# A change to a kernel

A Trainium2 kernel in Tile. Each change is traced through the code before it is run; then its result is given, and at the end why.

## The inputs

From the reference program:

~~~python
D_MODEL = 1024
BATCH = 1
SEQ = 512
DEPTH = 2
N_META = 16
CHUNK = 64
EPS = 1e-6
HG_HEADS = 4
HG_DIM = 128
HG_WIDTH = HG_HEADS * HG_DIM
RET_HEADS = 4
RET_DK = 32
RET_DV = 64
RET_QK_WIDTH = RET_HEADS * RET_DK
RET_V_WIDTH = RET_HEADS * RET_DV
ROPE_BASE = 10000.0
LRU_WIDTH = 256
LRU_BLOCKS = 4
LRU_BLOCK = LRU_WIDTH // LRU_BLOCKS
LRU_CONV = 4
LRU_C = 8.0
D_MIX = HG_WIDTH + RET_V_WIDTH + LRU_WIDTH
IN_SIZES = (HG_WIDTH, HG_WIDTH, HG_WIDTH, HG_WIDTH,
            RET_QK_WIDTH, RET_QK_WIDTH, RET_V_WIDTH, RET_V_WIDTH,
            LRU_WIDTH, LRU_WIDTH)
IN_COLS = sum(IN_SIZES)
IN_SPLITS = tuple(int(s) for s in np.cumsum(IN_SIZES)[:-1])
D_FF = 2816
FFN_CONV = 3
kernel_name = "hymba_hgrn2_retention_rglru_convffn"
_drawn_inputs = setup_inputs
def setup_inputs(seed: int = 0) -> dict:
    key = jax.random.key(seed)
    ks = jax.random.split(key, 24)
    f32 = jnp.float32
    def nrm(k, shape, scale):
        return scale * jax.random.normal(k, shape, f32)
    a_c = jax.random.uniform(ks[10], (DEPTH, LRU_WIDTH), f32, 0.9, 0.999)
    s = a_c ** (1.0 / LRU_C)
    return {
        "x": nrm(ks[0], (BATCH, SEQ, D_MODEL), 1.0),
        "meta_tokens": nrm(ks[1], (N_META, D_MODEL), 1.0),
        "norm_mix_g": 1.0 + nrm(ks[2], (DEPTH, D_MODEL), 0.02),
        "w_in": nrm(ks[3], (DEPTH, D_MODEL, IN_COLS), D_MODEL ** -0.5),
        "hg_lb_logits": nrm(ks[4], (DEPTH, HG_WIDTH), 0.1),
        "hg_norm_g": 1.0 + nrm(ks[5], (DEPTH, HG_DIM), 0.02),
        "ret_norm_g": 1.0 + nrm(ks[6], (DEPTH, RET_DV), 0.02),
        "lru_conv_w": nrm(ks[7], (DEPTH, LRU_CONV, LRU_WIDTH), LRU_CONV ** -0.5),
        "lru_conv_b": nrm(ks[8], (DEPTH, LRU_WIDTH), 0.01),
        "lru_gate_a_w": nrm(ks[9], (DEPTH, LRU_BLOCKS, LRU_BLOCK, LRU_BLOCK), LRU_BLOCK ** -0.5),
        "lru_gate_a_b": nrm(ks[11], (DEPTH, LRU_WIDTH), 0.01),
        "lru_gate_i_w": nrm(ks[12], (DEPTH, LRU_BLOCKS, LRU_BLOCK, LRU_BLOCK), LRU_BLOCK ** -0.5),
        "lru_gate_i_b": nrm(ks[13], (DEPTH, LRU_WIDTH), 0.01),
        "lru_lambda": jnp.log(s) - jnp.log1p(-s),
        "w_out": nrm(ks[14], (DEPTH, D_MIX, D_MODEL), D_MIX ** -0.5),
        "norm_ffn_g": 1.0 + nrm(ks[15], (DEPTH, D_MODEL), 0.02),
        "ffn_w_up": nrm(ks[16], (DEPTH, D_MODEL, 2 * D_FF), D_MODEL ** -0.5),
        "ffn_conv_w": nrm(ks[17], (DEPTH, FFN_CONV, 2 * D_FF), FFN_CONV ** -0.5),
        "ffn_conv_b": nrm(ks[18], (DEPTH, 2 * D_FF), 0.01),
        "ffn_w_down": nrm(ks[19], (DEPTH, D_FF, D_MODEL), D_FF ** -0.5),
        "final_norm_g": 1.0 + nrm(ks[20], (D_MODEL,), 0.02),
    }
def setup_inputs(seed=0):
    import zlib
    import numpy as np
    out = dict(_drawn_inputs(seed))
    spreads = {}
    factors = {'hg_lb_logits': 8.0,
     'hg_norm_g': 4.603,
     'ret_norm_g': 6.436,
     'lru_gate_a_b': 64.0,
     'lru_gate_i_b': 64.0,
     'norm_ffn_g': 2.734,
     'ffn_conv_b': 5.629,
     'final_norm_g': 8.699,
     'lru_conv_b': 5.655}
    for name, (base, spread) in spreads.items():
        noise = np.random.default_rng([zlib.crc32(name.encode()), seed]).standard_normal(out[name].shape)
        drawn = base * np.exp(spread * noise) if base else spread * noise
        out[name] = __import__('jax').numpy.asarray(drawn.astype(out[name].dtype))
    for name, factor in factors.items():
        out[name] = (out[name] * factor).astype(out[name].dtype)
    return out
~~~

## The kernel

This version passes the check below. Parts that the changes do not touch are left out, as marked.

~~~python
import math
from contextlib import ExitStack, nullcontext
import numpy as np
import concourse.bass as bass
import concourse.tile as tile
from concourse import mybir
from concourse._compat import with_exitstack
F32 = mybir.dt.float32
F32R = mybir.dt.float32r
I32 = mybir.dt.int32
AF = mybir.ActivationFunctionType
ALU = mybir.AluOpType
AX = mybir.AxisListType
PSUM = bass.MemoryType.PSUM
P = 128
D = 1024
KD = D // P
SEQ = 512
META = 16
T = SEQ + META
TP = 560
CH = 112
NCH = 5
DEPTH = 2
HH = 4
EPS = 1e-6
NIN = 26
NFF = 22
GROUPS = ((0, 4), (4, 8), (8, 12), (12, 16), (16, 22))
SUMS = {1: (0, 1, 2, 3)}
FAST = range(4, 22)
DOWNS = ((), (2, 2, 2, 2), (2, 2, 2, 2), (2, 2, 2, 2), (2, 2, 1, 1, 1, 1))
TM = 7
Q0 = 12
MAXH = 2
TB = 10
HN = 264
LRU_WAIT = 15.8
NORM_WAIT = 4.36
URGENT = {'h': 400, 'r': 400, 'n': 400, 'f': 400}
RET_WAIT = 0.2
LEVEL_WAIT = 2.8
W_BT = 1.13
W_ST = 2.46
W_PV = 1.8
W_QX = 0.88
W_VC = 0.97
W_KT = 1.04
W_NH = 4.74
W_RN = 6.55
W_DIA = 1.58
W_VT = 0.11
H_WAIT = 1.21
B_WAIT = 6.31
ORDER = 'x0 h0 h2 x1 h1 r y0 y1 h3 g0 s0 s1 g1 g2 g3'
ORDER1 = 'x0 h0 h2 x1 h1 r y0 y1 h3 g0 s0 s1 g1 g2 g3'
W_NB = 0.9
W_NA = 2.8
N0_WAIT = 1.3
NWARM = 13
NWARM2 = 4
NWARM3 = 4
CON_WAIT = 14.0
JOINT = 2
RW = CH + CH // 2
K_M1, K_M2, K_M4A, K_M4B, K_M8, K_M16A, K_M16B, NMK = 0, 56, 112, 168, 224, 280, 328, 376
HALVES = ((0, 264), (264, 264))
M_HQ, M_HF, M_HI, M_HG, M_RQ, M_RK, M_RV, M_RG, M_LX, M_LY = 0, 4, 8, 12, 16, 17, 18, 20, 22, 24
C_GMIX, C_GFFN, C_GFIN = 0, 8, 16
C_HGG, C_RETG = 24, 25
C_CW, C_CB, C_BA, C_BI = 26, 34, 36, 38
C_FW = 40
C_FB = C_FW + 3 * 2 * NFF
NPAR = C_FB + 2 * NFF
X_B11, X_B21, X_B22, X_T1, X_T2, X_T3, X_T4 = range(7)
C_LAM, C_LB = 0, 2 * DEPTH
NPRE = C_LB + 4 * DEPTH
K_ID, K_CEN, K_DIAG, K_CAUS, K_KVM, K_HEAD, K_G112 = 0, 128, 256, 368, 480, 736, 740
NKON = 742
@with_exitstack
def hybrid_trunk_kernel(ctx, tc, x, w_in, w_out, w_up, w_down, par, pre_in, lru_w, kon, msk, rope, out):
    nc = tc.nc
    V, S, G, PE = nc.vector, nc.scalar, nc.gpsimd, nc.tensor
    const = ctx.enter_context(tc.tile_pool(name="const", bufs=1))
    wpool = ctx.enter_context(tc.tile_pool(name="wpool", bufs=4))
    tpool = ctx.enter_context(tc.tile_pool(name="tpool", bufs=1))
    ps_mm = ctx.enter_context(tc.tile_pool(name="ps_mm", bufs=4, space=PSUM))
    ps_mx = ctx.enter_context(tc.tile_pool(name="ps_mx", bufs=4, space=PSUM))
    uid = [0]
    def nm(s):
        uid[0] += 1
        return f"{s}_{uid[0]}"
    def big(tag="t", bufs=None, shape=(P, TP), dt=F32):
        if tag == "t":
            return own(tag, n_t[0], shape, dt)
        return tpool.tile(list(shape), dt, tag=tag, name=nm(tag), bufs=bufs)
    n_t = [TB]
    phase = [None]
    def own(tag, bufs, shape, dt=F32):
        return phase[0].tile(list(shape), dt, tag=tag, name=nm(tag), bufs=bufs)
    def half(tag="hs", bufs=4):
        return tpool.tile([P, 264], F32, tag=tag, name=nm(tag), bufs=bufs)
    clk = [0.0]
    live = []
    queued = []
    done = set()
    def mm(o, a, b, start=True, stop=True, **kw):
        PE.matmul(o, a, b, start=start, stop=stop, **kw)
        n = 1
        for d in b.shape[1:]:
            n *= d
        clk[0] += (n / 2400 + 0.003) if b.dtype == F32R else (4 * max(n, 64) / 2400 + 0.006)
    def tr(o, a, n=P):
        PE.transpose(o, a, ident[0:n, 0:n])
        clk[0] += 0.22
    def launch(key, gen, wait):
        queued.append([gen, clk[0] + wait, key])
    def tick():
        heads = sum(1 for m in live if m[2][0] == "h")
        for m in list(queued):
            if m[2][0] == "h":
                if heads >= MAXH:
                    continue
                heads += 1
            queued.remove(m)
            live.append(m)
        for m in list(live):
            if clk[0] >= m[1]:
                try:
                    with tc.high_priority(URGENT[m[2][0]]) if m[2][0] in URGENT else nullcontext():
                        d = next(m[0])
                    m[1] = d + clk[0]
                except StopIteration:
                    live.remove(m)
                    done.add(m[2])
    def finish(key):
        while key not in done:
            clk[0] += 0.3
            tick()
    def mx():
        return ps_mx.tile([P, 512], F32, tag="mx", name=nm("mx"))
    hT = const.tile([P, KD, T], F32, tag="hT", name="hT")
    xh = const.tile([P, KD, T], F32R, tag="xh", name="xh")
    xl = const.tile([P, KD, T], F32R, tag="xl", name="xl")
    kc = const.tile([P, NKON], F32, tag="kc", name="kc")
    mk = const.tile([P, NMK], I32, tag="mk", name="mk")
    pr = [const.tile([P, NPAR], F32, tag=f"pr{l}", name=f"pr{l}") for l in range(DEPTH)]
    gw = [const.tile([P, 4, P], F32, tag=f"gw{l}", name=f"gw{l}") for l in range(DEPTH)]
    pre = const.tile([P, NPRE], F32, tag="pre", name="pre")
    mean0 = const.tile([P, 1], F32, tag="mean0", name="mean0")
    ones = const.tile([P, P], F32, tag="ones", name="ones")
    eps = const.tile([P, 1], F32, tag="eps", name="eps")
    one = const.tile([P, 1], F32, tag="one", name="one")
    neg = const.tile([P, 1], F32, tag="neg", name="neg")
    lbt = const.tile([P, 3, HH], F32, tag="lbt", name="lbt")
    lru_c = [const.tile([P, 2], F32, tag=f"lc{l}", name=f"lc{l}") for l in range(DEPTH)]
    ident = kc[:, K_ID:K_ID + P]
    m_cen = kc[:, K_CEN:K_CEN + P]
    m_diag = kc[0:CH, K_DIAG:K_DIAG + CH]
    m_caus = kc[0:CH, K_CAUS:K_CAUS + CH]
    m_kv = kc[:, K_KVM:K_KVM + 256]
    m_head = kc[:, K_HEAD:K_HEAD + 4]
    g112 = kc[:, K_G112:K_G112 + 1]
    raw_src, items = [], []
    group = {"r": [M_RK, M_RQ, M_RV, M_RV + 1]}
    for h in range(HH):
        group[f"h{h}"], group[f"g{h}"] = [M_HF + h, M_HQ + h, M_HI + h], [M_HG + h]
    for j in range(2):
        group[f"x{j}"], group[f"y{j}"], group[f"s{j}"] = [M_LX + j], [M_LY + j], [M_RG + j]
    orders = [[m for k in o.split() for m in group[k]] for o in (ORDER, ORDER1)]
    def plain(src, kn, ring="raw"):
        raw_src.append((src, kn, ring))
        items.append(("p" if ring == "raw" else "q", len(raw_src) - 1, kn))
    for l in range(DEPTH):
        for m in orders[l]:
            plain(w_in[l, m], KD)
        for m in range(KD):
            plain(w_out[l, m], KD)
        for g, (k0, k1) in enumerate(GROUPS):
            rows = iter(range(KD))
            for i, j in enumerate(range(k0, k1)):
                down = [next(rows) for _ in range(DOWNS[g][i] if g else 0)]
                if j in FAST:
                    raw_src.extend((w_up[l, r], KD, "raw") for r in (j, NFF + j))
                    ri = len(raw_src) - 2
                    items.extend((k, ri, KD) for k in "ab")
                    for q, m in enumerate(down):
                        plain(w_down[l, m, :, slice(*GROUPS[g - 1]), :], 4, "rd")
                        if q == 0:
                            items.append(("c", ri, KD))
# ... lines 191 to 200 left out
    def fetch(upto):
        while n_raw[0] <= min(upto, len(raw_src) - 1):
            i = n_raw[0]
            src, kn, ring = raw_src[i]
            if ring == "raw":
                r = wpool.tile([P, KD * P], F32, tag="raw", name=nm("raw"), bufs=3)
            else:
                r = own("rd", 2, (P, 4 * P))
            nc.sync.dma_start(r[:, 0:kn * P].rearrange("p (k c) -> p k c", c=P), src)
            raws[i] = (r, kn)
            n_raw[0] += 1
    def wtiles():
        return (wpool.tile([P, KD * P], F32R, tag="wh", name=nm("wh")),
                wpool.tile([P, KD * P], F32R, tag="wl", name=nm("wl")))
    def cut_in_two(src, n, c=None, by_dma=False):
        wh, wl = wtiles()
        h, l_, = wh[:, 0:n], wl[:, 0:n]
        if c is not None:
            h, l_ = (v.rearrange("p (a c) -> p a c", c=c) for v in (h, l_))
        split(src, h, l_, by_dma)
        return wh, wl
    def prep(upto):
        while n_prep[0] <= min(upto, len(items) - 1):
# ... lines 224 to 235 left out
            else:
# ... lines 237 to 243 left out
                else:
                    s = own("ss", 2, (P, 4 * HN))
                    p0, p1 = (s[:, o * hn:(o + 1) * hn].rearrange("p (a c) -> p a c", c=P) for o in range(2))
                    if kind == "b":
# ... lines 248 to 255 left out
            n_prep[0] += 1
    def product(w, xs, t0, n, ks, ps, first, last):
        wh, wl = w
        for a, k in enumerate(ks):
            hi, lo = xs[k](t0, n)
            c = slice(k * P, (k + 1) * P)
            mm(ps[:, 0:n], wh[:, c], hi, start=(first and a == 0), stop=False)
            mm(ps[:, 0:n], wh[:, c], lo, start=False, stop=False)
            mm(ps[:, 0:n], wl[:, c], hi, start=False, stop=(last and a == len(ks) - 1))
            if a % 2 == 1:
                tick()
    def run_units(todo, xs, halves, ks=None, first=0, last=0, between=None, late=0, joint=0):
        n = len(todo)
        ks = list(range(len(xs))) if ks is None else ks
        blocks = []
        i = 0
        while i < n:
            if i == 0 and first:
                b = min(first, n)
            elif last and i == n - last:
                b = last
            else:
                b = 1
            blocks.append(range(i, i + b))
            i += b
        for blk in blocks:
            ws = {}
            for hi_, (t0, cn) in enumerate(halves):
                split_k = late if (late and blk[0] == 0 and hi_ == 0) else 0
                held = {}
                if joint and blk[0] == 0:
                    t0, cn = halves[hi_]
                    for u in blk[:joint]:
                        if u not in ws:
                            ws[u] = take()
                        held[u] = ps_mm.tile([P, 512], F32, tag="mm", name=nm("mm"))
                    for a, k in enumerate(ks):
                        for u in held:
                            product(ws[u], xs, t0, cn, [k], held[u], a == 0, a == len(ks) - 1)
                        tick()
                    for u in held:
                        todo[u][1](hi_, t0, cn, held[u])
                for u in blk:
                    if u in held:
                        continue
                    if u not in ws:
                        ws[u] = take()
                    if len(todo[u]) > 3:
                        t0, cn = todo[u][3][hi_]
                    ps = ps_mm.tile([P, 512], F32, tag="mm", name=nm("mm"))
                    if split_k:
                        held[u] = ps
                        product(ws[u], xs, t0, cn, ks[:-split_k], ps, True, False)
                        continue
                    product(ws[u], xs, t0, cn, ks, ps, True, True)
                    if todo[u][0] is not None:
                        finish(todo[u][0])
                    todo[u][1](hi_, t0, cn, ps)
                for u in held if split_k else ():
                    product(ws[u], xs, t0, cn, ks[-split_k:], held[u], False, True)
                    todo[u][1](hi_, t0, cn, held[u])
                if len(blk) > 1 and between is not None:
                    between(blk, hi_)
            for u in blk:
                if todo[u][2] is not None:
                    todo[u][2]()
    def take():
        i = n_pop[0]
        n_pop[0] += 1
        prep(i + 3)
        return ready.pop(i)
    def pair_products(xs, kp, n, evac, between):
        def q(v, x, ps, first):
            for a in range(kp):
                hi, lo = xs(a, x)
                mm(ps[:, 0:n], v[0](a), hi, start=(first and a == 0), stop=False, skip_group_check=True)
                mm(ps[:, 0:n], v[0](a), lo, start=False, stop=False, skip_group_check=True)
                mm(ps[:, 0:n], v[1](a), hi, start=False, stop=(a == kp - 1), skip_group_check=True)
                tick()
        def part(w, o):
            return tuple((lambda a, t=t: t[:, (o + a) * P:(o + a + 1) * P]) for t in w)
        def rows(w, which):
            return tuple((lambda a, t=t: t[:, (2 * a + which) * P:(2 * a + which + 1) * P]) for t in w)
        ba, bb, bc = mx(), *(ps_mm.tile([P, 512], F32, tag="mm", name=nm("mm")) for _ in range(2))
# ... lines 340 to 346 left out
        evac("q5", bb)
        q(part(w, kp), X_T2, ba, False)
        evac("u", ba)
        between(0)
        w = take()
        q(part(w, 0), X_B22, bb, False)
        evac("c12", bb)
        q(part(w, kp), X_T3, ba, False)
        evac("v", ba)
        between(1)
        q(part(take(), 0), X_T4, ba, False)
        evac("c21", ba)
    def split(src, hi, lo, by_dma=False):
        S.copy(hi, src)
        if by_dma:
            S.activation(lo, src, AF.Copy, scale=-1.0)
            G.dma_start(lo, src, accum_op=ALU.add)
        else:
            V.tensor_tensor(lo, src, hi.bitcast(F32), op=ALU.subtract)
    accs = {}
    def norm_sq(k, t0, n, apart=False):
        if k == 0 or apart and k == KD - 1:
            a = half("acc", 3) if k == 0 else half("hs")
            accs.setdefault(t0, []).append(a)
            S.activation(a[:, 0:n], hT[:, k, t0:t0 + n], AF.Square)
            return
        a = accs[t0][0]
        sq = half("hs")
        S.activation(sq[:, 0:n], hT[:, k, t0:t0 + n], AF.Square)
        V.tensor_tensor(a[:, 0:n], a[:, 0:n], sq[:, 0:n], op=ALU.add)
    def warm(n):
        if n:
            ps = mx()
            for _ in range(n):
                PE.matmul(ps[:, 0:P], ones, ones, start=True, stop=True)
    def rstd(terms, n):
# ... lines 383 to 385 left out
        for a, t in enumerate(terms):
            for i in range(m):
                mm(ps[0:w, 8 * i + a:8 * i + a + 1], t[:, i * w:(i + 1) * w], mean0[:, 0:1])
        ss, sd, rs = (big("sm", 9, (P, 20)) for _ in range(3))
        V.tensor_reduce(ss[0:w, 0:m], ps[0:w, 0:8 * m].rearrange("p (i a) -> p i a", a=8)[:, :, 0:len(terms)],
                        axis=AX.X, op=ALU.add)
        S.activation(sd[0:w, 0:m], ss[0:w, 0:m], AF.Sqrt, bias=eps[0:w], scale=1.0)
        V.reciprocal(rs[0:w, 0:m], sd[0:w, 0:m])
        dg = half("dg", 1)
# ... lines 395 to 397 left out
    def spread(dgw, n):
        dg, w = dgw
        ps = mx()
        mm(ps[:, 0:n], ones[0:w, :], dg[0:w, 0:n])
        return ps[:, 0:n]
    def norm_rest(t0, n, emit):
        d = rstd(accs.pop(t0), n)
        yield W_NB if t0 + n == T else W_NA
        rs = spread(d, n)
        for k in range(KD):
            emit(k, rs)
    def norm_emit(l, col, t0, n, k, rs):
        y = half("hs")
        V.scalar_tensor_tensor(y[:, 0:n], hT[:, k, t0:t0 + n], pr[l][:, col + k:col + k + 1], rs,
                               op0=ALU.mult, op1=ALU.mult)
        split(y[:, 0:n], xh[:, k, t0:t0 + n], xl[:, k, t0:t0 + n])
    def norm_split(l, col, t0, n):
        yield from norm_rest(t0, n, lambda k, rs: norm_emit(l, col, t0, n, k, rs))
    def norm_later(key, f, *a):
        launch(key, f(*a), NORM_WAIT if key[2] and key[0] == 'n' else N0_WAIT)
    def whole(hi, lo):
        return lambda t0, n: (hi[:, t0:t0 + n], lo[:, t0:t0 + n])
    xs_norm = [whole(xh[:, k], xl[:, k]) for k in range(KD)]
    def pieces(t0, n):
        o, e = t0, t0 + n
        while o < e:
            c, q = divmod(o, CH)
            if q == 0 and e - o >= CH:
                k = (e - o) // CH
                yield c, k, 0, CH, o - t0
                o += k * CH
            else:
                m = min(CH - q, e - o)
                yield c, 1, q, m, o - t0
                o += m
    def hgrn_tiles(q0):
        d = {k: big() for k in ("P", "B", "A", "vT")}
        d["Q"] = own("rr", 3, (P, NCH, RW))
        G.memset(d["P"][:, T:TP], 1.0)
        G.memset(d["Q"][:, NCH - 1, T - (NCH - 1) * CH:CH], 0.0)
        if q0:
            G.memset(d["Q"][:, 0, 0:q0], 0.0)
        for k in ("B", "vT"):
            G.memset(d[k][:, T:TP], 0.0)
        return d
    def hgrn_evac(l, h, d):
        def f(i, t0, n, ps):
            S.activation(d["P"][:, t0:t0 + n], ps[:, 0:n], AF.Sigmoid)
            S.activation(d["B"][:, t0:t0 + n], ps[:, 0:n], AF.Sigmoid, scale=-1.0)
            if l > 0:
                S.activation(d["P"][:, t0:t0 + n], d["P"][:, t0:t0 + n], AF.Identity,
                             bias=lbt[:, 0, h:h + 1], scale=lbt[:, 1, h:h + 1])
        def q(i, t0, n, ps):
            sg = half("hs")
            S.activation(sg[:, 0:n], ps[:, 0:n], AF.Sigmoid)
            sc = lbt[:, 2, h:h + 1] if l > 0 else float(P ** -0.5)
            for c, k, o, m, at in pieces(t0, n):
                V.scalar_tensor_tensor(
                    d["Q"][:, c:c + k, o:o + m],
                    sg[:, at:at + k * m].rearrange("p (c t) -> p c t", t=m), sc,
                    ps[:, at:at + k * m].rearrange("p (c t) -> p c t", t=m), op0=ALU.mult, op1=ALU.mult)
        def v(i, t0, n, ps):
            S.copy(d["vT"][:, t0:t0 + n], ps[:, 0:n])
        return f, q, v
    def hgrn(l, h, d, on):
        Pf, B, rr, A, vT = d["P"], d["B"], d["Q"], d["A"], d["vT"]
        a3 = A[:, :].rearrange("p (c t) -> p c t", t=CH)
        b3 = B[:, :].rearrange("p (c t) -> p c t", t=CH)
        sc = own("sc", 2, (CH, NCH, CH))
        vc = own("vc", 2, (CH, NCH, P))
        bt = own("bt", 1, (CH, NCH - 1, P))
        Tb = own("tb", 2, (P, 560))
        p3 = Pf[:, :].rearrange("p (c t) -> p c t", t=CH)
        t2, t4, t8, t16, t32, t64, tot = (
            Tb[:, o * NCH:(o + n) * NCH].rearrange("p (c b) -> p c b", b=n)
            for o, n in ((0, 56), (56, 28), (84, 14), (98, 7), (105, 4), (109, 2), (111, 1)))
        def mul(o, a, b):
            V.tensor_tensor(o, a, b, op=ALU.mult)
        def blocks(x, n, hb, which):
            return (x[:, :, 0:2 * n * hb].rearrange("p c (n two h) -> p c n two h", two=2, h=hb)[:, :, :, which, :])
        def decays(t, n, which):
            return t[:, :, 0:2 * n].rearrange("p c (n two) -> p c n two", two=2)[:, :, :, which]
        def grow(x, n, hb, t, which):
            o = blocks(x, n, hb, which)
            mul(o, o, decays(t, n, 1 - which).unsqueeze(3).to_broadcast([P, NCH, n, hb]))
        def scores(w):
            pp = (mx(), mx())
            for c in range(NCH):
                mm(pp[c // 3][0:CH, (c % 3) * w:(c % 3 + 1) * w], B[:, c * CH:(c + 1) * CH], rr[:, c, 0:w])
            return [(slice(0, 3), 3, pp[0][0:CH, 0:3 * w].rearrange("p (c w) -> p c w", w=w)),
                    (slice(3, 5), 2, pp[1][0:CH, 0:2 * w].rearrange("p (c w) -> p c w", w=w))]
        def put(cs, k, src, n, hb, m):
            o = blocks(sc[:, cs, :], n, hb, 1)
            V.copy_predicated(o, mk[0:CH, m:m + n * hb].rearrange("p (n h) -> p n h", h=hb).unsqueeze(1)
                              .to_broadcast([CH, k, n, hb]), src.rearrange("p c (n h) -> p c n h", h=hb))
        mul(a3, rr[:, :, 0:CH], p3)
        S.copy(rr[:, :, CH:RW].unsqueeze(3), blocks(a3, 56, 1, 1))
        yield W_DIA
        ss = scores(RW)
        grow(b3, 56, 1, p3, 0)
        grow(a3, 56, 1, p3, 1)
        mul(t2, decays(p3, 56, 0), decays(p3, 56, 1))
        for cs, k, s_ in ss:
            mul(sc[:, cs, :], s_[:, :, 0:CH], m_diag.unsqueeze(1).to_broadcast([CH, k, CH]))
            put(cs, k, s_[:, :, CH:RW], 56, 1, K_M1)
        rr = own("rr", 3, (P, NCH, RW))
        S.copy(rr[:, :, 0:56].rearrange("p c (n h) -> p c n h", h=2), blocks(a3, 28, 2, 1))
        grow(a3, 28, 2, t2, 1)
# ... lines 506 to 518 left out
        yield LEVEL_WAIT
        ss = scores(168)
        grow(b3, 28, 2, t2, 0)
        grow(b3, 14, 4, t4, 0)
        grow(a3, 14, 4, t4, 1)
        mul(t8, decays(t4, 14, 0), decays(t4, 14, 1))
        for cs, k, s_ in ss:
            put(cs, k, s_[:, :, 0:56], 28, 2, K_M2)
            put(cs, k, s_[:, :, 56:112], 14, 4, K_M4A)
            put(cs, k, s_[:, :, 112:168], 14, 4, K_M4B)
        rr = own("rr", 3, (P, NCH, RW))
        S.copy(rr[:, :, 0:56].rearrange("p c (n h) -> p c n h", h=8), blocks(a3, 7, 8, 1))
        grow(a3, 7, 8, t8, 1)
# ... lines 532 to 536 left out
        yield LEVEL_WAIT
        ss = scores(152)
        grow(b3, 7, 8, t8, 0)
        grow(b3, 3, 16, t16, 0)
        grow(a3, 3, 16, t16, 1)
        mul(t32[:, :, 0:3], decays(t16, 3, 0), decays(t16, 3, 1))
        V.tensor_copy(t32[:, :, 3], t16[:, :, 6])
        for cs, k, s_ in ss:
            put(cs, k, s_[:, :, 0:56], 7, 8, K_M8)
            put(cs, k, s_[:, :, 56:104], 3, 16, K_M16A)
            put(cs, k, s_[:, :, 104:152], 3, 16, K_M16B)
        def part(x, lo, hi, t, i):
            mul(x[:, :, lo:hi], x[:, :, lo:hi], t[:, :, i:i + 1].to_broadcast([P, NCH, hi - lo]))
        rr = own("rr", 3, (P, NCH, RW))
        S.copy(rr[:, :, 0:32], a3[:, :, 32:64])
        S.copy(rr[:, :, 32:48], a3[:, :, 96:CH])
# ... lines 553 to 557 left out
        yield LEVEL_WAIT
        ss = scores(144)
        part(b3, 0, 32, t32, 1)
        part(b3, 64, 96, t32, 3)
        part(b3, 0, 64, t64, 1)
        part(a3, 64, CH, t64, 0)
        mul(tot, t64[:, :, 0:1], t64[:, :, 1:2])
        for cs, k, s_ in ss:
            for r0, w0, c0, n in ((0, 0, 32, 32), (64, 32, 96, 16), (0, 48, 64, 48), (32, 96, 64, 48)):
                S.copy(sc[r0:r0 + 32, cs, c0:c0 + n], s_[r0:r0 + 32, :, w0:w0 + n])
# ... lines 568 to 574 left out
        for c in range(NCH - 1):
            mm(pk[:, c * P:(c + 1) * P], bt[:, c, :], vc[:, c, :])
        st = own("st", 2, (P, NCH - 1, P))
        V.tensor_copy(st[:, 0, :], pk[:, 0:P])
        for c in range(1, NCH - 1):
            V.scalar_tensor_tensor(st[:, c, :], st[:, c - 1, :], tot[:, c, :], pk[:, c * P:(c + 1) * P],
                                   op0=ALU.mult, op1=ALU.add)
        yield W_ST
        parts = [(mx(), big("t", TB, (CH, 4, P)), 0, 4), (mx(), own("u", 1, (CH, 1, P)), 4, 1)]
        ss, sd, rs = (big("sm", 9, (P, 20))[0:CH] for _ in range(3))
        for o, sq, c0, k in parts:
            for c in range(k):
                mm(o[0:CH, c * P:(c + 1) * P], sc[:, c0 + c, :], vc[:, c0 + c, :], start=True, stop=(c0 + c == 0))
                if c0 + c > 0:
                    mm(o[0:CH, c * P:(c + 1) * P], A[:, (c0 + c) * CH:(c0 + c + 1) * CH], st[:, c0 + c - 1, :],
                       start=False, stop=True)
            S.activation(sq, o[0:CH, 0:k * P].rearrange("p (c e) -> p c e", e=P), AF.Square)
            V.tensor_reduce(ss[:, c0:c0 + k], sq, axis=AX.X, op=ALU.add)
        S.activation(sd[:, 0:NCH], ss[:, 0:NCH], AF.Sqrt, bias=eps[0:CH], scale=1.0 / P)
        V.reciprocal(rs[:, 0:NCH], sd[:, 0:NCH])
        for o, sq, c0, k in parts:
# ... lines 596 to 605 left out
    def retention(l, kr, qr, vT, on):
        kq = []
        for j, r in ((0, kr), (1, qr)):
            cs_, sn_ = big(), big()
            nc.scalar.dma_start(cs_[:, 0:T], rope[:, 2 * j, :])
            nc.scalar.dma_start(sn_[:, 0:T], rope[:, 2 * j + 1, :])
            sw = big()
            V.stream_shuffle(sw[:, 0:T], r[:, 0:T], mask=swap)
            V.tensor_tensor(sw[:, 0:T], sw[:, 0:T], sn_[:, 0:T], op=ALU.mult)
# ... lines 615 to 619 left out
        for v in vT:
            G.memset(v[:, T:TP], 0.0)
        vc = [own("vc", 2, (CH, NCH, P)) for _ in range(2)]
        for c in range(NCH):
            pv = mx()
# ... lines 625 to 628 left out
            yield W_VC
        ktt = own("bt", 1, (CH, NCH - 1, P))
        pk = mx()
        for c in range(NCH - 1):
# ... lines 633 to 635 left out
        osb = []
        ss = big("sm", 9, (P, 20))[0:CH]
        R = None
        for c in range(NCH):
            cs = slice(c * CH, (c + 1) * CH)
            qx = big()[:, 0:HH * CH].rearrange("p (h t) -> p h t", t=CH)
            V.tensor_tensor(qx, qt[:, cs].unsqueeze(1).to_broadcast([P, HH, CH]),
                            m_head.unsqueeze(2).to_broadcast([P, HH, CH]), op=ALU.mult)
            yield W_QX
            p = mx()
            mm(p[0:CH, 0:HH * CH], kt[:, cs], qx.rearrange("p h t -> p (h t)"))
            sc = big()[0:CH, 0:HH * CH].rearrange("p (h t) -> p h t", t=CH)
            V.tensor_tensor(sc, p[0:CH, 0:HH * CH].rearrange("p (h t) -> p h t", t=CH),
                            m_caus.unsqueeze(1).to_broadcast([CH, HH, CH]), op=ALU.mult)
            yield W_PV
            if c % 2 == 0:
                po = mx()
                osb.append(big())
            at = (c % 2) * 256
            if R is not None:
                mm(po[0:CH, at:at + 256], qt[:, cs], R, start=True, stop=False)
            for hd in range(HH):
                mm(po[0:CH, at + hd * 64:at + hd * 64 + 64], sc[:, hd, :], vc[hd // 2][:, c, hd % 2 * 64:hd % 2 * 64 + 64],
                   start=(R is None), stop=(R is None or hd == HH - 1))
            if c < NCH - 1:
                pkv = mx()
                for j in range(2):
                    mm(pkv[:, j * P:(j + 1) * P], ktt[:, c, :], vc[j][:, c, :])
                Rn = own("st", 2, (P, 512))[:, 0:256]
                V.tensor_tensor(Rn, pkv[:, 0:256], m_kv, op=ALU.mult)
                if R is not None:
                    V.scalar_tensor_tensor(Rn, R, g112, Rn, op0=ALU.mult, op1=ALU.add)
                R = Rn
            if c % 2 == 1 or c == NCH - 1:
                n = at + 256
                S.copy(osb[-1][0:CH, 0:n], po[0:CH, 0:n])
                sq = big()
                S.activation(sq[0:CH, 0:n], po[0:CH, 0:n], AF.Square)
                V.tensor_reduce(ss[:, 8 * (c // 2):8 * (c // 2) + n // 64],
                                sq[0:CH, 0:n].rearrange("p (g e) -> p g e", e=64), axis=AX.X, op=ALU.add)
        sd, rs = (big("sm", 9, (P, 20))[0:CH] for _ in range(2))
        S.activation(sd, ss, AF.Sqrt, bias=eps[0:CH], scale=1.0 / 64)
        V.reciprocal(rs, sd)
        for i in range(3):
# ... lines 680 to 694 left out
    def lru_prep(l):
        lam = pre[:, C_LAM + 2 * l:C_LAM + 2 * l + 2]
        tt = const.tile([P, 5, 2], F32, tag=f"lp{l}", name=f"lp{l}")
# ... lines 698 to 713 left out
    def lb_prep():
        a0, a1 = pre[:, C_LB:C_LB + 4], pre[:, C_LB + 4:C_LB + 8]
        tt = const.tile([P, 4, 4], F32, tag="lbp", name="lbp")
# ... lines 717 to 730 left out
    def lru(l, j, xp, on):
        p = pr[l]
        xc = big()
        cw = C_CW + 4 * j
        S.activation(xc[:, 0:T], xp[:, 3:3 + T], AF.Identity, bias=p[:, C_CB + j:C_CB + j + 1],
                     scale=p[:, cw + 3:cw + 4])
        for i in (2, 1, 0):
            V.scalar_tensor_tensor(xc[:, 0:T], xp[:, i:i + T], p[:, cw + i:cw + i + 1], xc[:, 0:T],
                                   op0=ALU.mult, op1=ALU.add)
        r, ig = big(), big()
        yield LRU_WAIT
        for (t0, n) in HALVES:
            for (dst, wi, bc) in ((r, 0, C_BA), (ig, 1, C_BI)):
                ps = mx()
                mm(ps[:, 0:n], gw[l][:, 2 * wi + j, :], xc[:, t0:t0 + n])
                S.activation(dst[:, t0:t0 + n], ps[:, 0:n], AF.Sigmoid, bias=p[:, bc + j:bc + j + 1], scale=1.0)
            yield 0.5
        th, rd = big(), big()
        S.activation(th[:, 0:T], r[:, 0:T], AF.Tanh, scale=lru_c[l][:, j:j + 1])
        V.tensor_tensor(ig[:, 0:T], ig[:, 0:T], xc[:, 0:T], op=ALU.mult)
        S.activation(r[:, 0:T], th[:, 0:T], AF.Identity, bias=one, scale=1.0)
        for (t0, n) in HALVES:
            V.reciprocal(rd[:, t0:t0 + n], r[:, t0:t0 + n])
        S.activation(th[:, 0:T], th[:, 0:T], AF.Sqrt)
        V.scalar_tensor_tensor(th[:, 0:T], th[:, 0:T], 2.0, rd[:, 0:T], op0=ALU.mult, op1=ALU.mult)
        V.tensor_tensor(th[:, 0:T], th[:, 0:T], ig[:, 0:T], op=ALU.mult)
        S.activation(rd[:, 0:T], rd[:, 0:T], AF.Identity, bias=neg, scale=2.0)
        V.tensor_tensor_scan(on[:, 0:T], rd[:, 0:T], th[:, 0:T], 0.0, op0=ALU.mult, op1=ALU.add)
    def silu_gate(on, hi, lo):
        def f(i, t0, n, ps):
            sg = half("hs")
            S.activation(sg[:, 0:n], ps[:, 0:n], AF.Sigmoid)
            V.tensor_tensor(sg[:, 0:n], sg[:, 0:n], ps[:, 0:n], op=ALU.mult)
            V.tensor_tensor(sg[:, 0:n], sg[:, 0:n], on[:, t0:t0 + n], op=ALU.mult)
            split(sg[:, 0:n], hi[:, t0:t0 + n], lo[:, t0:t0 + n])
        return f
    def gelu_gate(on, hi, lo):
        def f(i, t0, n, ps):
            y, q = half("hs"), half("hs")
            S.activation(q[:, 0:n], ps[:, 0:n], AF.Square, scale=math.sqrt(0.044715))
            V.scalar_tensor_tensor(y[:, 0:n], q[:, 0:n], 1.0, ps[:, 0:n], op0=ALU.add, op1=ALU.mult)
            S.activation(y[:, 0:n], y[:, 0:n], AF.Sigmoid, scale=2.0 * math.sqrt(2.0 / math.pi))
            V.tensor_tensor(y[:, 0:n], y[:, 0:n], ps[:, 0:n], op=ALU.mult)
            V.tensor_tensor(y[:, 0:n], y[:, 0:n], on[:, t0:t0 + n], op=ALU.mult)
            split(y[:, 0:n], hi[:, t0:t0 + n], lo[:, t0:t0 + n])
        return f
    def resid(m):
        def f(i, t0, n, ps):
            V.tensor_tensor(hT[:, m, t0:t0 + n], hT[:, m, t0:t0 + n], ps[:, 0:n], op=ALU.add)
        return f
    def layer(l):
        lastl = l == DEPTH - 1
        phase[0], n_t[0] = tc.alloc_tile_pool(name=f"mixers{l}", bufs=1), TB
        mg = [None] * KD
        plan = {}
        ons = [None] * KD
        def get_on(k):
            if ons[k] is None:
                ons[k] = own("on", 4, (P, T))
            return ons[k]
        def gate_evac(kind, k):
            def f(i, t0, n, ps):
                if mg[k] is None:
                    mg[k] = (own("ah", KD, (P, T), F32R), own("al", KD, (P, T), F32R))
                kind(get_on(k), *mg[k])(i, t0, n, ps)
            return f
        for h in range(HH):
            box = {}
            def lazy(j, h=h, box=box):
                def f(i, t0, n, ps):
                    if not box:
                        box["d"] = hgrn_tiles(Q0 if lastl else 0)
                        box["f"] = hgrn_evac(l, h, box["d"])
                    box["f"][j](i, t0, n, ps)
                return f
            def fin(h=h, box=box):
                def g():
                    yield from hgrn(l, h, box["d"], get_on(h))
                launch(("h", l, h), g(), H_WAIT)
# ... lines 810 to 813 left out
        def keep(key, pad=0, z=0):
            def f(i, t0, n, ps):
                if key not in rb:
                    rb[key] = big()
                    if pad:
                        G.memset(rb[key][:, 0:pad], 0.0)
                    if z:
                        G.memset(rb[key][:, 0:z], 0.0)
                S.copy(rb[key][:, pad + t0:pad + t0 + n], ps[:, 0:n])
            return f
        def rfin():
            def g():
                yield 0.0
                yield from retention(l, rb["k"], rb["q"], [rb["v0"], rb["v1"]], [get_on(4), get_on(5)])
            launch(("r", l), g(), RET_WAIT)
        def lfin(j):
            def g():
                yield from lru(l, j, rb[f"x{j}"], get_on(6 + j))
            launch(("l", l, j), g(), 0.6)
        plan[M_RK], plan[M_RQ] = (None, keep("k"), None), (None, keep("q", z=Q0 if lastl else 0), None)
        plan[M_RV], plan[M_RV + 1] = (None, keep("v0"), None), (None, keep("v1"), rfin)
        for j in range(2):
            plan[M_LX + j] = (None, keep(f"x{j}", 3), lambda j=j: lfin(j))
            plan[M_RG + j] = (("r", l), gate_evac(silu_gate, 4 + j), None)
            plan[M_LY + j] = (("l", l, j), gate_evac(gelu_gate, 6 + j), None)
        hv = ((Q0, 258), (Q0 + 258, 258)) if lastl else HALVES
        for m in (M_RQ, M_RG, M_RG + 1, M_LY, M_LY + 1, *range(M_HQ + 1, M_HQ + HH), *range(M_HG, M_HG + HH)):
            plan[m] = (*plan[m], hv)
        run_units([plan[m] for m in orders[l]], xs_norm, HALVES, first=4, joint=0 if l else JOINT)
        def resid_sq(m):
            def f(i, t0, n, ps):
                with tc.high_priority(URGENT['n']):
                    V.tensor_tensor(hT[:, m, t0:t0 + n], hT[:, m, t0:t0 + n], ps[:, 0:n], op=ALU.add)
                    norm_sq(m, t0, n, t0 + n == T)
            return f
        def norm_next(blk, hi_):
            if KD - 1 in blk:
                norm_later(("n", l, hi_), norm_split, l, C_GFFN, *hv[hi_])
        run_units([(None, resid_sq(m), None) for m in range(KD)], [whole(*a) for a in mg], hv, ks=[0, 1, 2, 6, 7, 4, 5, 3],
                  first=4, last=4, between=norm_next)
        phase[0].release()
        phase[0], n_t[0] = tc.alloc_tile_pool(name=f"mlp{l}", bufs=1), TM
        c0 = META if lastl else 0
        cn = T - c0
        hd = ((META, 256), (272, 256)) if lastl else HALVES
        act = {}
        def conv(u, c, m):
            w = C_FW + 3 * m
            for i in (1, 0):
                V.scalar_tensor_tensor(c[:, 0:cn], u[:, i + c0:i + c0 + cn], pr[l][:, w + i:w + i + 1],
                                       c[:, 0:cn], op0=ALU.mult, op1=ALU.add)
        def tap(u, c, m, a, b, src):
            S.activation(c[:, a - c0:b - c0], src, AF.Identity, bias=pr[l][:, C_FB + m:C_FB + m + 1],
                         scale=pr[l][:, C_FW + 3 * m + 2:C_FW + 3 * m + 3])
        def new_u():
            u, c = big(), big()
            if c0 == 0:
                G.memset(u[:, 0:2], 0.0)
            return u, c
        def gate(j, us):
            u, c = us["g"]
            conv(u, c, j)
            S.activation(c[:, 0:cn], c[:, 0:cn], AF.Silu)
        def value(j, us):
            u, c = us["v"]
            conv(u, c, NFF + j)
            V.tensor_tensor(c[:, 0:cn], c[:, 0:cn], us["g"][1][:, 0:cn], op=ALU.mult)
            act[j] = own("ah", 8, (P, T), F32R), own("al", 8, (P, T), F32R)
            split(c[:, 0:cn], *(x[:, c0:T] for x in act[j]))
        def up_pair(j):
            us = {}
            def ev(key, m):
                def f(i, t0, n, ps):
                    if key not in us:
                        us[key] = new_u()
                    u, c = us[key]
                    S.copy(u[:, 2 + t0:2 + t0 + n], ps[:, 0:n])
                    o = max(t0, c0)
                    tap(u, c, m, o, t0 + n, ps[:, o - t0:n])
                return f
            return [(None, ev("g", j), lambda: gate(j, us)), (None, ev("v", NFF + j), lambda: value(j, us))]
        (h0, hn), (h1, _) = hv
        tsum = own("th", 1, (P, KD // 2, 4, HN), F32R), own("tl", 1, (P, KD // 2, 4, HN), F32R)
        def sum_pair(a):
            st_ = own("ss", 2, (P, 4 * HN))[:, 0:4 * hn].rearrange("p (i t) -> p i t", t=hn)
            t1, t2, t3, t4 = (st_[:, i] for i in range(4))
            (h11, l11), (h12, l12), (h21, l21), (h22, l22) = (
                tuple(x[:, k, o:o + hn].bitcast(F32) for x in (xh, xl)) for k in (2 * a, 2 * a + 1) for o in (h0, h1))
            V.tensor_tensor(t4, h22, l22, op=ALU.add)
            V.tensor_tensor(t3, h12, l12, op=ALU.add)
            V.tensor_tensor(t1, h11, t3, op=ALU.subtract)
            V.tensor_tensor(t1, t1, l11, op=ALU.add)
            V.tensor_tensor(t3, t4, t3, op=ALU.subtract)
            V.scalar_tensor_tensor(t2, t1, -1.0, t4, op0=ALU.mult, op1=ALU.subtract)
            V.scalar_tensor_tensor(t4, t2, -1.0, h21, op0=ALU.mult, op1=ALU.subtract)
            V.tensor_tensor(t4, t4, l21, op=ALU.subtract)
            split(st_, *(x[:, a, :, 0:hn] for x in tsum))
        def xs_fast(a, x):
            if x >= X_T1:
                return tuple(t[:, a, x - X_T1, 0:hn] for t in tsum)
            k, o = {X_B11: (2 * a, h0), X_B21: (2 * a + 1, h0), X_B22: (2 * a + 1, h1)}[x]
            return xh[:, k, o:o + hn], xl[:, k, o:o + hn]
        def up_fast(j, halves):
            us = {k: new_u() for k in "gv"}
            ug, uv = (us[k][0][:, 2 + h0:2 + T] for k in "gv")
            def evac(what, ps):
                p = ps[:, 0:hn]
                if what == "c11":
                    S.copy(ug[:, 0:hn], p)
                elif what == "u":
                    S.copy(ug[:, hn:2 * hn], p)
                elif what == "q5":
                    S.activation(uv[:, hn:2 * hn], p, AF.Copy, scale=-1.0)
                elif what == "c11b":
                    V.tensor_tensor(ug[:, 0:hn], ug[:, 0:hn], p, op=ALU.add)
                elif what == "c12":
                    V.tensor_tensor(ug[:, hn:2 * hn], ug[:, hn:2 * hn], p, op=ALU.add)
                    u, c = us["g"]
                    tap(u, c, j, c0, T, u[:, 2 + c0:2 + T])
                    gate(j, us)
                elif what == "v":
                    V.tensor_tensor(uv[:, hn:2 * hn], uv[:, hn:2 * hn], p, op=ALU.subtract)
                else:
                    S.activation(uv[:, 0:hn], p, AF.Copy, scale=-1.0)
                    u, c = us["v"]
                    tap(u, c, NFF + j, c0, T, u[:, 2 + c0:2 + T])
                    value(j, us)
            cut_at = (len(halves) + 1) // 2
            def between(i):
                for f in (halves[:cut_at], halves[cut_at:])[i]:
                    f()
            pair_products(xs_fast, KD // 2, hn, evac, between)
        def down_halves(m, xs):
            w = []
            def f(t0, n):
                if not w:
                    w.append(take())
                ps = ps_mm.tile([P, 512], F32, tag="mm", name=nm("mm"))
                product(w[0], xs, t0, n, range(len(xs)), ps, True, True)
                resid(m)(0, t0, n, ps)
            return [lambda t0=t0, n=n: f(t0, n) for t0, n in hd]
        for g, (k0, k1) in enumerate(GROUPS):
            rows = iter(range(KD))
            prev = [whole(*act[k]) for k in range(*GROUPS[g - 1])] if g else []
            for i, j in enumerate(range(k0, k1)):
                halves = [f for _ in range(DOWNS[g][i] if g else 0) for f in down_halves(next(rows), prev)]
                if j in FAST:
                    up_fast(j, halves)
                else:
                    if j == 0:
                        run_units([u for i_ in range(2) for u in up_pair(i_)], xs_norm, hv, first=4)
                    elif j > 1:
                        run_units(up_pair(j), xs_norm, hv)
                    if j in SUMS:
                        for a in SUMS[j]:
                            sum_pair(a)
        def final(t0, n):
            ys = {}
            def emit(k, rs):
                if k % 2 == 0:
                    ys[0] = big("t", TB, (P, 2, 256))
                y = ys[0]
                V.scalar_tensor_tensor(y[:, k % 2, 0:n], hT[:, k, t0:t0 + n], pr[l][:, C_GFIN + k:C_GFIN + k + 1],
                                       rs, op0=ALU.mult, op1=ALU.mult)
                if k % 2 == 1:
                    nc.sync.dma_start(out[(k - 1) * P:(k + 1) * P, t0 - META:t0 - META + n]
                                      .rearrange("(j p) t -> p j t", p=P), y[:, :, 0:n])
            yield from norm_rest(t0, n, emit)
        def norm_after(blk, hi_):
            if KD - 1 not in blk:
                return
            if lastl:
                norm_later(("f", l, hi_), final, *hd[hi_])
            else:
                norm_later(("n", l + 1, hi_), norm_split, l + 1, C_GMIX, *hd[hi_])
        run_units([(None, resid_sq(m), None) for m in range(KD)], [whole(*act[k]) for k in range(*GROUPS[-1])],
                  hd, first=4, late=1, last=4, between=norm_after)
        if lastl:
            finish(("f", l, 1))
        phase[0].release()
    with tc.manual_schedule(engines={mybir.EngineType.PE, mybir.EngineType.SP}):
        V.memset(eps, EPS)
        V.memset(one, 1.0)
        G.memset(mean0, 1.0 / D)
        G.memset(ones, 1.0)
        V.memset(neg, -1.0)
        S.activation(big("sm", 9, (P, 20))[:, 0:1], one, AF.Sqrt)
        (a0, an), (b0, bn) = HALVES
        for k in (0, 4):
            nc.sync.dma_start(hT[:, k:k + 4, a0:a0 + an], x[:, k:k + 4, a0:a0 + an])
        fetch(0)
        nc.sync.dma_start(kc[:, 0:P], kon[:, 0:P])
        nc.sync.dma_start(pr[0], par[0])
        nc.sync.dma_start(hT[:, 0:4, b0:b0 + bn], x[:, 0:4, b0:b0 + bn])
        fetch(1)
        nc.sync.dma_start(hT[:, 4:8, b0:b0 + bn], x[:, 4:8, b0:b0 + bn])
        fetch(2)
        nc.sync.dma_start(kc[:, P:], kon[:, P:])
        warm(NWARM)
        ws = []
        def cut(i):
            fetch(i)
            r, kn = raws.pop(i)
            wh, wl = ready[i] = wtiles()
            n_prep[0] = i + 1
            ws.append((r, wh, wl))
        def hi(i, k0, k1):
            r, wh, wl = ws[i]
            S.copy(wh[:, k0 * P:k1 * P], r[:, k0 * P:k1 * P])
        def lo(i, k0, k1):
            r, wh, wl = ws[i]
            V.tensor_tensor(wl[:, k0 * P:k1 * P], r[:, k0 * P:k1 * P], wh[:, k0 * P:k1 * P].bitcast(F32),
                            op=ALU.subtract)
        def sq_s(k):
            t = half("acc", 3)
            S.activation(t[:, 0:an], hT[:, k, a0:a0 + an], AF.Square)
            return t
        def sq_v(k):
            t = half("hs")
            V.tensor_tensor(t[:, 0:an], hT[:, k, a0:a0 + an], hT[:, k, a0:a0 + an], op=ALU.mult)
            return t
        def add(a, b):
            V.tensor_tensor(a[:, 0:an], a[:, 0:an], b[:, 0:an], op=ALU.add)
        ya, bs = {}, {}
        def bsq(*ks):
            for k in ks:
                bs[k] = half("acc", 3)
                S.activation(bs[k][:, 0:bn], hT[:, k, b0:b0 + bn], AF.Square)
        def badd(*ks):
            for k in ks:
                V.tensor_tensor(bs[0][:, 0:bn], bs[0][:, 0:bn], bs[k][:, 0:bn], op=ALU.add)
        def scale(k):
            ya[k] = half("hs")
            V.scalar_tensor_tensor(ya[k][:, 0:an], hT[:, k, a0:a0 + an], pr[0][:, C_GMIX + k:C_GMIX + k + 1], rs,
                                   op0=ALU.mult, op1=ALU.mult)
            S.copy(xh[:, k, a0:a0 + an], ya[k][:, 0:an])
        def rem(k):
            V.tensor_tensor(xl[:, k, a0:a0 + an], ya[k][:, 0:an], xh[:, k, a0:a0 + an].bitcast(F32), op=ALU.subtract)
        with tc.manual_schedule(engines={mybir.EngineType.Activation, mybir.EngineType.DVE}):
            terms = []
            for k in (0, 4):
                s0, v0 = sq_s(k), sq_v(k + 1)
                s1, v1 = sq_s(k + 2), sq_v(k + 3)
                add(v0, s0)
                add(v1, s1)
                terms += [v0, v1]
            for i in range(4):
                cut(i)
            hi(0, 0, 8)
            lo(0, 0, 8)
            d = rstd(terms, an)
            bsq(0, 1, 2)
            hi(1, 0, 4)
            hi(1, 4, 8)
            badd(1, 2)
            lo(1, 0, 4)
            warm(NWARM2)
            rs = spread(d, an)
            warm(NWARM3)
            bsq(3)
            scale(0)
            scale(1)
# ... lines 1076 to 1094 left out
        def second_half():
            yield B_WAIT
            yield from norm_split(0, C_GMIX, b0, bn)
        def rest():
            yield CON_WAIT
            nc.sync.dma_start(gw[0], lru_w[0])
            nc.sync.dma_start(pre, pre_in)
            nc.sync.dma_start(mk, msk)
            for l in range(DEPTH):
                lru_prep(l)
            lb_prep()
            yield 60.0
            nc.sync.dma_start(gw[1], lru_w[1])
            nc.sync.dma_start(pr[1], par[1])
# ... lines 1109 to 1112 left out
def _tables():
# ... lines 1114 to 1120 left out
    lg = np.log1p(-np.exp2(-5.0 - np.arange(4)))
    hd = np.arange(P) // 32
    g112 = np.exp(lg * CH)
    kon[:, K_KVM:K_KVM + 256] = (hd[:, None] == (np.arange(256) // 64)[None, :]) * g112[hd][:, None]
    kon[:, K_HEAD:K_HEAD + 4] = hd[:, None] == np.arange(4)[None, :]
    kon[:, K_G112] = g112[hd]
    msk = np.zeros((P, NMK), np.int32)
    t1, si = np.arange(CH), np.arange(CH)[:, None]
    def later(h, n):
        return t1[:2 * n * h][(t1[:2 * n * h] // h) % 2 == 1][None, :]
# ... lines 1131 to 1143 left out
    loc = np.arange(T) % CH
    up = np.exp(lg[hd][:, None] * loc[None, :])
    dn = np.exp(-lg[hd][:, None] * loc[None, :]) * 32 ** -0.5
    rope = np.stack([c * dn, sg * dn, c * up, sg * up], axis=1)
    return kon.astype(np.float32), msk, rope.astype(np.float32)
def _layout(a):
# ... lines 1150 to 1152 left out
    def tiles(w):
        l, k, m = w.shape
        return w.reshape(l, k // P, P, m // P, P).transpose(0, 3, 2, 1, 4)
# ... lines 1156 to 1159 left out
    def col(v):
        return v.reshape(-1, P).T
# ... lines 1162 to 1164 left out
    for l in range(DEPTH):
        p = par[l]
        p[:, C_GMIX:C_GMIX + 8] = col(f["norm_mix_g"][l])
        p[:, C_GFFN:C_GFFN + 8] = col(f["norm_ffn_g"][l])
        p[:, C_GFIN:C_GFIN + 8] = col(f["final_norm_g"])
# ... lines 1170 to 1188 left out
_INS = ["x", "w_in", "w_out", "w_up", "w_down", "par", "pre", "lru_w", "kon", "msk", "rope"]
def kernel(**inputs):
    import concourse.bacc as _bacc
    from concourse.bass_utils import run_bass_kernel_spmd as _run
    nc = _bacc.Bacc("TRN2", target_bir_lowering=False, num_devices=1)
    laid = _layout(inputs)
    arrays, args = {}, []
    for name in _INS:
        a = np.ascontiguousarray(laid[name])
        arrays[f"in_{name}_dram"] = a
        args.append(nc.dram_tensor(f"in_{name}_dram", a.shape, mybir.dt.from_np(a.dtype), kind="ExternalInput").ap())
    args.append(nc.dram_tensor("out_0_dram", (D, SEQ), F32, kind="ExternalOutput").ap())
    with tile.TileContext(nc) as tc:
        hybrid_trunk_kernel(tc, *args)
    r = _run(nc, [arrays], core_ids=[0])
# ... lines 1204 to 1206 left out
~~~

## The check

Each version is built for the chip and then run in the instruction-level simulator with its race detector on. The run must end, and the outputs must be finite and agree with the reference within bounds. A version can fail by a data race, a semaphore race, a deadlock, NaN or inf, wrong values, a read of memory that it has not written, or a refusal by the build. The simulator fills memory that was never written with NaN and refuses most reads of bytes that still belong to an earlier tile. Tile gives a tile its slot at its first write; tiles of one tag take their slots in the order in which the code first writes them, while other ready work may be reordered; a deadlock over slots is found when the kernel is built.

## Change 1, to the kernel above

~~~diff
--- before.py
+++ after.py
@@ -99,7 +99,7 @@
     def own(tag, bufs, shape, dt=F32):
         return phase[0].tile(list(shape), dt, tag=tag, name=nm(tag), bufs=bufs)
     def half(tag="hs", bufs=4):
-        return tpool.tile([P, 264], F32, tag=tag, name=nm(tag), bufs=bufs)
+        return tpool.tile([P, 324], F32, tag=tag, name=nm(tag), bufs=bufs)
     clk = [0.0]
     live = []
     queued = []
@@ -971,7 +971,7 @@
             ys = {}
             def emit(k, rs):
                 if k % 2 == 0:
-                    ys[0] = big("t", TB, (P, 2, 256))
+                    ys[0] = own("ss", 2, (P, 4 * HN))[:, 0:2 * n].rearrange("p (j t) -> p j t", t=n)
                 y = ys[0]
                 V.scalar_tensor_tensor(y[:, k % 2, 0:n], hT[:, k, t0:t0 + n], pr[l][:, C_GFIN + k:C_GFIN + k + 1],
                                        rs, op0=ALU.mult, op1=ALU.mult)
@@ -979,15 +979,16 @@
                     nc.sync.dma_start(out[(k - 1) * P:(k + 1) * P, t0 - META:t0 - META + n]
                                       .rearrange("(j p) t -> p j t", p=P), y[:, :, 0:n])
             yield from norm_rest(t0, n, emit)
+        ends = ((META, 324), (META + 324, 188)) if lastl else HALVES
         def norm_after(blk, hi_):
             if KD - 1 not in blk:
                 return
             if lastl:
-                norm_later(("f", l, hi_), final, *hd[hi_])
+                norm_later(("f", l, hi_), final, *ends[hi_])
             else:
-                norm_later(("n", l + 1, hi_), norm_split, l + 1, C_GMIX, *hd[hi_])
+                norm_later(("n", l + 1, hi_), norm_split, l + 1, C_GMIX, *ends[hi_])
         run_units([(None, resid_sq(m), None) for m in range(KD)], [whole(*act[k]) for k in range(*GROUPS[-1])],
-                  hd, first=4, late=1, last=4, between=norm_after)
+                  ends, first=4, late=1, last=4, between=norm_after)
         if lastl:
             finish(("f", l, 1))
         phase[0].release()
~~~

### Trace

1. Hunks in order.
 - `half` goes from `[P, 264]` to `[P, 324]` F32 in `tpool`. Printed tags: `hs` (4), `acc` (3), `dg` (1).
 - `final` takes `ys[0]` from `ss` (2 slots, `(P, 4 * HN)`) instead of `t`, viewed as `[P, 2, n]`.
 - `ends` becomes (16, 324), (340, 188) in the last layer, else `HALVES`. It feeds `run_units`, `norm_later` and, through them, `resid_sq`, `norm_sq`, `rstd`, `spread` and `final`.

2. Coverage. 16+324 = 340 and 340+188 = 528 = T. Act tiles are written over `x[:, c0:T]`, columns 16..527, so both pieces read written bytes. The earlier `down_halves` still use `hd`, (16,256) and (272,256). The new first piece reads hT columns from both, all through Tile tiles with tracked dependencies. Output columns are 0..323 and 324..511, disjoint and complete.

3. PSUM. A product writes 324 fp32 = 1296 bytes, inside one 2048-byte bank. `spread` writes the same width. The `late=1` block holds four `mm` tiles with bufs=4, as many as there are slots, and their evacuation precedes the second piece. Nothing exceeds the 512-column limit the Trainium skill gives under "PSUM — Partial Sum Buffer".

4. Do the norm sums match their keys? `norm_sq` stores under t0 = 16 and 340; `final` pops 16 and 340. `apart` is true for 340+188 = 528, so k=7 appends a second term there. The lines choosing `m` and `w` in `rstd` are left out. Three pieces of 108 and two of 94 would fit 128 partitions, but nothing is concluded about the unseen choice.

5. Does the `ss` view fit? 2*324 = 648 of 1056 columns; the second piece uses 376. For k=0 and 1 the two rows are written, then the SP DMA reads them. The third pair (k=4) waits for the first pair's DMA, the last (k=6) for the second's. SP emits these DMAs in the same order, each depending only on earlier writes, so two slots rotate without a cycle. VectorE writes SBUF and DMA reads SBUF, both legal.

6. Is the first final emitted before `finish(("f", l, 1))` ends? The second piece of units 4..7 has 4*18 products of 188/2400+0.003 = 0.081, about 5.9. The first final needs about 1.3+2.8 = 4.1 after launch. The second needs a further 2.2 after 5.9. The first is done earlier, so all its output DMAs are emitted, and `dg` is read before its next write.

7. Space. `half` widens long-lived tiles in a kernel full of large ones, so the mlp phase is summed per partition with 32-byte padding.
 - const: hT, xh, xl 3*16896 = 50688; kc 2976; mk 1504; pr 2*864 = 1728; gw 2*2048 = 4096; ones 512; small ones (pre 64, mean0 32, eps/one/neg 96, lbt 64, lc 64, lp 128, lbp 64) 512. Total 62016.
 - wpool: raw 3*4096, wh 4*4096, wl 4*4096 = 45056.
 - tpool before: 8*1056 = 8448, sm 9*96 = 864. Total 9312.
 - mlp: t 7*2240 = 15680; rd 2*2048 = 4096; ss 2*4224 = 8448; ah and al 16*2112 = 33792; th and tl 2*16896 = 33792. Total 95808.

 Before: 62016+45056+9312+95808 = 212192.

8. What is the limit? The Trainium skill's "SBUF — State Buffer" page gives 224 KiB active minus 16 KiB of descriptor scratch, 208 KiB = 212992 bytes. The old kernel leaves 800 bytes.

9. After the change a `half` tile is 1296 bytes, padded to 1312. Eight take 10496, which is 2048 more. The new mlp total is 214240, over by 1248. Without padding on the `half` tiles it is 214112, still over by 1120. Moving `ys` frees nothing: `t` keeps seven slots sized by its 560-column tiles, and `ss` already had two slots of 4224.

10. Can lifetimes rescue it? `tpool`, `const` and `wpool` stay open for the whole kernel, and `mixers` is released before `mlp` opens, so the sum already counts only one phase. The mixers phase needs t 22400, rr 10080, sc 4480, vc 5120, bt 2048, tb 4480, st 4096, u 512, on 8448, ah and al 33792 = 95456. With 107072+10496+864 that gives 213888, also over by 896. Left-out lines could only add tiles.

11. Weighing. Indices, banks, slot rotation and emission order close. The allocation does not fit in either phase, on any schedule, and is met while building. The remaining doubt is the allocator's exact limit. The forecast is a build refusal for lack of SBUF space.

Verdict before the run: the build refuses it (chance of passing: 14 in 100).

### Result

The version was refused by the build.

~~~text
ValueError: Not enough space for pool "mixers0" with 93.21875 kb per partition, max_allocated=0 in MemoryType.SB. There was 92.1875 kb per partition left
  Pool allocated at kernel.py:783
  line 1203, in kernel: hybrid_trunk_kernel(tc, *args)
~~~

## Trying a fix

Steps 9 and 10 found it: step 10's 95456 bytes are the message's 93.21875 kb for "mixers0", against 92.1875 kb left. The widened `half` sets it off. Only the 324-column norm tiles need width, and `t`'s 560-column slots provide it without new space.

~~~diff
--- before.py
+++ after.py
@@ -100,5 +100,5 @@
         return phase[0].tile(list(shape), dt, tag=tag, name=nm(tag), bufs=bufs)
     def half(tag="hs", bufs=4):
-        return tpool.tile([P, 324], F32, tag=tag, name=nm(tag), bufs=bufs)
+        return tpool.tile([P, 264], F32, tag=tag, name=nm(tag), bufs=bufs)
     clk = [0.0]
     live = []
@@ -367,10 +367,10 @@
     def norm_sq(k, t0, n, apart=False):
         if k == 0 or apart and k == KD - 1:
-            a = half("acc", 3) if k == 0 else half("hs")
+            a = big() if n > 264 else half("acc", 3) if k == 0 else half("hs")
             accs.setdefault(t0, []).append(a)
             S.activation(a[:, 0:n], hT[:, k, t0:t0 + n], AF.Square)
             return
         a = accs[t0][0]
-        sq = half("hs")
+        sq = big() if n > 264 else half("hs")
         S.activation(sq[:, 0:n], hT[:, k, t0:t0 + n], AF.Square)
         V.tensor_tensor(a[:, 0:n], a[:, 0:n], sq[:, 0:n], op=ALU.add)
@@ -392,5 +392,5 @@
         S.activation(sd[0:w, 0:m], ss[0:w, 0:m], AF.Sqrt, bias=eps[0:w], scale=1.0)
         V.reciprocal(rs[0:w, 0:m], sd[0:w, 0:m])
-        dg = half("dg", 1)
+        dg = big() if n > 264 else half("dg", 1)
         V.tensor_tensor(dg[0:w, 0:n].rearrange("p (i t) -> p i t", t=w), ident[0:w, 0:w].unsqueeze(1).to_broadcast([w, m, w]),
                         rs[0:w, 0:m].unsqueeze(2).to_broadcast([w, m, w]), op=ALU.mult)
~~~

Every pool returns to its earlier size, which was built before. Only the 324-column piece takes `t` tiles: one accumulator, seven squares and one `dg` over seven slots, after the last up products' tiles. The accumulator stays live while the squares turn over, which needs slots taken as they come free, as `retention` already does. The left-out choice of `m` and `w` in `rstd` for 324 and 188 columns, and emission timing near `finish`, remain the doubts. Chance of passing: 80 in 100.

The patched version passed the check.

The patched version passed, not run on a chip. The run confirms that the pools fit and that nine wide tiles turn over in seven `t` slots without deadlock. It also settles the forecast's two doubts, left-out `rstd` lines and timing at `finish`. The patch cures the fault: only the widening of `half` is given up, while `ends` and the `ss` output tiles stay. No hunk was tested alone, and no other printed place needs mending.

## Why change 1 failed

The rule comes from the message: a pool opened while others stay open must fit in what they leave. `tpool` stays open throughout, so `half`'s growth, 256 bytes on each of eight slots, comes off both phase pools. At 264 columns the earlier version was protected by margins of 992 bytes for the mixers phase and 640 for the `mlp` phase.

On a chip. The build refuses this version, so no program exists and nothing reaches a chip.

The trace in hindsight. The forecast of the trace was right, and steps 9 and 10 decided it.

The margins are off by 160 bytes. Step 8, "leaves 800 bytes": by the message's remainder it is 94400 + 2048 - 95808 = 640. Step 9, "over by 1248": 95808 - 94400 = 1408, and its unpadded "over by 1120" is 1280. Step 10, "also over by 896": 1056. The printed persistent tiles give 118432 bytes, while 212992 - 94400 = 118592; the source of the 160 is not printed.

The refusal settles step 11's doubt about the allocator's limit. Step 4 left `rstd` open because of left-out lines; the patched version's pass shows that they handle pieces of 324 and 188 columns.

To carry over. When a shared helper's tile is widened, multiply the padded growth by every slot of every tag it serves, and add it to the persistent pools beside each phase pool, the first one opened included.
